# A change to a kernel

A Trainium2 kernel in raw Bass. Each change is traced through the code before it is run; then its result is given, and at the end why.

## The inputs

From the reference program:

~~~python
D_MODEL = 1024
BATCH = 1
SEQ = 1024
DEPTH = 1
D_POOL = D_MODEL
POOL_WINDOWS = (2, 4, 8, 16)
POOL_GROUPS = len(POOL_WINDOWS)
POOL_GROUP_WIDTH = D_POOL // POOL_GROUPS
D_SSM = D_MODEL
SSM_GROUP = 16
SSM_GROUPS = D_SSM // SSM_GROUP
SSM_STATE = 64
DT_MIN = 1e-3
DT_MAX = 1e-1
RMS_EPS = 1e-6
IN_SPLITS = (D_POOL, 2 * D_POOL, 2 * D_POOL + D_SSM, 2 * D_POOL + 2 * D_SSM,
             2 * D_POOL + 2 * D_SSM + D_MODEL)
IN_COLS = 2 * D_POOL + 2 * D_SSM + 2 * D_MODEL
kernel_name = 'hybrid_pool_s5_gated_block'
_drawn_inputs = setup_inputs
def setup_inputs(seed: int = 0) -> dict:
    key = jax.random.key(seed)
    ks = jax.random.split(key, 24)
    f32 = jnp.float32
    def nrm(k, shape, s):
        return jax.random.normal(k, shape, f32) * s
    G, P, H = SSM_GROUPS, SSM_STATE, SSM_GROUP
    n_idx = jnp.arange(P, dtype=f32)
    return {
        'x': nrm(ks[0], (BATCH, SEQ, D_MODEL), 1.0),
        'c': nrm(ks[1], (BATCH, D_MODEL), 1.0),
        'w_ada': nrm(ks[2], (DEPTH, D_MODEL, 3 * D_MODEL), 0.5 * D_MODEL ** -0.5),
        'b_ada': nrm(ks[3], (DEPTH, 3 * D_MODEL), 0.02),
        'norm_pre': 1.0 + nrm(ks[4], (DEPTH, D_MODEL), 0.02),
        'norm_post': 1.0 + nrm(ks[5], (DEPTH, D_MODEL), 0.02),
        'w_in': nrm(ks[6], (DEPTH, D_MODEL, IN_COLS), D_MODEL ** -0.5),
        'pool_w': nrm(ks[7], (DEPTH, POOL_GROUPS, POOL_GROUP_WIDTH, POOL_GROUP_WIDTH),
                      POOL_GROUP_WIDTH ** -0.5),
        'pool_scale': 1.0 + nrm(ks[8], (DEPTH, D_POOL), 0.02),
        'ssm_a_re': -0.5 + nrm(ks[9], (DEPTH, G, P), 0.01),
        'ssm_a_im': math.pi * n_idx + nrm(ks[10], (DEPTH, G, P), 0.01),
        'ssm_log_dt': jax.random.uniform(ks[11], (DEPTH, G), f32,
                                         math.log(DT_MIN), math.log(DT_MAX)),
        'ssm_b_re': nrm(ks[12], (DEPTH, G, P, H), (2 * H) ** -0.5),
        'ssm_b_im': nrm(ks[13], (DEPTH, G, P, H), (2 * H) ** -0.5),
        'ssm_c_re': nrm(ks[14], (DEPTH, G, H, P), P ** -0.5),
        'ssm_c_im': nrm(ks[15], (DEPTH, G, H, P), P ** -0.5),
        'ssm_d': nrm(ks[16], (DEPTH, G, H), 0.5),
        'glu_w': nrm(ks[17], (DEPTH, D_SSM, D_SSM), D_SSM ** -0.5),
        'glu_b': nrm(ks[18], (DEPTH, D_SSM), 0.02),
        'w_branch_pool': nrm(ks[19], (DEPTH, D_POOL, D_MODEL), D_POOL ** -0.5),
        'w_branch_ssm': nrm(ks[20], (DEPTH, D_SSM, D_MODEL), D_SSM ** -0.5),
        'w_out': nrm(ks[21], (DEPTH, D_MODEL, D_MODEL), D_MODEL ** -0.5),
    }
def setup_inputs(seed=0):
    import zlib
    import numpy as np
    out = dict(_drawn_inputs(seed))
    spreads = {}
    factors = {'norm_pre': 6.655,
     'norm_post': 22.46,
     'pool_scale': 25.821,
     'ssm_a_re': 64.0,
     'ssm_a_im': 43.256,
     'ssm_log_dt': 50.68,
     'ssm_b_re': 61.04,
     'ssm_b_im': 61.2,
     'ssm_c_re': 59.496,
     'ssm_c_im': 61.12,
     'glu_w': 6.216,
     'glu_b': 64.0}
    for name, (base, spread) in spreads.items():
        noise = np.random.default_rng([zlib.crc32(name.encode()), seed]).standard_normal(out[name].shape)
        drawn = base * np.exp(spread * noise) if base else spread * noise
        out[name] = __import__('jax').numpy.asarray(drawn.astype(out[name].dtype))
    for name, factor in factors.items():
        out[name] = (out[name] * factor).astype(out[name].dtype)
    return out
~~~

## The kernel

This version passes the check below. Parts that the changes do not touch are left out, as marked.

~~~python
from contextlib import ExitStack
import concourse.bass as bass
from concourse import mybir
from concourse.alu_op_type import AluOpType as ALU
ACT = mybir.ActivationFunctionType
F32 = mybir.dt.float32
F32R = mybir.dt.float32r
I32 = mybir.dt.int32
P = 128
D = 1024
KT = D // P
SEQ = 1024
CH = 8
# ... lines 14 to 21 left out
EPS = 1e-6
# ... lines 23 to 39 left out
USES, JOBS = list(FIRST), list(FIRST)
# ... lines 41 to 53 left out
JOB = {u: j for j, u in enumerate(JOBS)}
# ... lines 55 to 82 left out
def previous(p):
    if p == 4:
        return JOB[USES[0]]
# ... lines 86 to 88 left out
    return None if q < 0 else JOB[USES[q]]
# ... lines 90 to 106 left out
    def do(self, ins):
        self.did(ins)
        self.landed()
def build(nc, x, c_d, cols_d, consts_d, a_re_d, a_im_d, log_dt_d, bc_d, w_ada_d, wstream_d, pool_d, w_out_d, out):
    ctx = ExitStack()
    with ctx:
# ... lines 113 to 142 left out
        mod_out = at("mod_out", [P, 2, D], gt_at)
# ... lines 144 to 173 left out
        wo_raw = at("wo_raw", [P, KT, D], b_at)
        wo_lo = at("wo_lo", [P, KT, D], b_at, F32R)
        wo_hi_big = at("wo_hi", [P, KT, D], bop_at, F32R)
        wo_hi_first = [at(f"wo_hi{n}", [P, D], raw_at + o * TILE, F32R) for n, o in enumerate((2, 4, 1, 0))]
# ... lines 178 to 228 left out
        cols = new("cols", [P, 56])
# ... lines 230 to 233 left out
        gate_col = new("gate_col", [P, KT])
        glub = new("glub", [P, KT])
        r8 = new("r8", [P, KT, GB])
        stat = new("stat", [P, 6, 8])
        eye_c = at("eye_c", [P, GB, P + SG], cur[0])
        pw_raw = new("pw_raw", [P, 4, P])
        gate_row = at("gate_row", [P, D], cur[0])
        silu_row = at("silu_row", [P, D], cur[0])
# ... lines 242 to 245 left out
        npre, b_ada = cols[:, 0:8], cols[:, 8:32]
        npost, pscale, glu_b = cols[:, 32:40], cols[:, 40:48], cols[:, 48:56]
# ... lines 248 to 254 left out
        def bank_of(j, i):
# ... lines 256 to 258 left out
            if i == P2:
                return ps[1][:, HALF:D] if j else psb[:, 0:HALF]
            return ps[0][:, 0:HALF] if even else psb[:, HALF:D]
# ... lines 262 to 278 left out
        gate_d = scratch("gate_d", [D])
# ... lines 280 to 287 left out
        hi_done, mm_done = sem("hi_done"), sem("mm_done")
        job_out = two("job_out") + [sem("job_out2")]
        v_sums, par_in, xt_taken = sem("v_sums"), sem("par_in"), sem("xt_taken")
        c_in, silu_ready, mod_ready = sem("c_in"), sem("silu_ready"), sem("mod_ready")
# ... lines 292 to 328 left out
        gate_taken, gate_ready, gate_stored, row_in = (sem("gate_taken"), sem("gate_ready"),
# ... lines 330 to 335 left out
        o_sums, o_var, o_root, o_ready = sem("o_sums"), sem("o_var"), sem("o_root"), sem("o_ready")
        out_stored = two("out_stored")
        block = ctx.enter_context(nc.Block())
        def slot(u):
            return SLOT[JOB[u]]
        def evicted(u):
            return SLOT[:JOB[u] + 1].count(slot(u))
        x_view = x.rearrange("o (c t) d -> (o t) c d", t=CH)
        o_view = out.rearrange("o (c t) d -> (o t) c d", t=CH)
        def newton(steps, cols_, factor):
            tt, stt, ts = nc.vector.tensor_tensor, nc.vector.scalar_tensor_tensor, nc.vector.tensor_scalar
            var, root, r, t = stat[:, 1, cols_], stat[:, 2, cols_], stat[:, 3, cols_], stat[:, 4, cols_]
            steps.do(nc.vector.reciprocal(r, root))
            steps.do(tt(t, r, r, ALU.mult))
            steps.do(stt(t, t, -0.5, var, ALU.mult, ALU.mult))
            steps.do(stt(t, t, 1.5, r, ALU.add, ALU.mult))
            if factor != 1.0:
                steps.do(ts(t, t, factor, None, ALU.mult))
        MAGIC = 12582912.0
        par = {}
        off = c_at + 6 * TILE
        for nme in ["are", "aim", "ldt", "dt"]:
            par[nme] = at("par_" + nme, [P, G], off)[:, :]
# ... lines 359 to 367 left out
        for nme in ["f_re", "f_im", "den", "num", "t1", "t2"]:
            par[nme] = at("par_" + nme, [P, G], off)[:, :]
# ... lines 370 to 376 left out
        for nme in ["t3", "t4"]:
            par[nme] = at("par_" + nme, [P, G], off)[:, :]
# ... lines 379 to 384 left out
        def s5_steps(eng, steps):
            do, tt, ts = steps.do, eng.tensor_tensor, eng.tensor_scalar
# ... lines 387 to 399 left out
            return do, tt, ts, cmul, square
        def rounded(steps, out_, in_, scale):
            steps.do(nc.vector.tensor_scalar(out_, in_, scale, MAGIC, ALU.mult, ALU.add))
            steps.do(nc.vector.tensor_scalar(out_, out_, MAGIC, None, ALU.subtract))
        def exp(steps, out_, in_, width):
            do = steps.do
            tt, stt, ts = nc.vector.tensor_tensor, nc.vector.scalar_tensor_tensor, nc.vector.tensor_scalar
            k, r, p, q = (wide[z][:, 0:width] for z in ("k", "r", "p", "q"))
            do(ts(q, in_, -87.0, 88.0, ALU.max, ALU.min))
            rounded(steps, k, q, 1.4426950408889634)
            do(stt(r, k, -0.693359375, q, ALU.mult, ALU.add))
            do(stt(r, k, 2.12194440054690583e-4, r, ALU.mult, ALU.add))
            c = [1.0, 1 / 2, 1 / 6, 1 / 24, 1 / 120, 1 / 720]
            do(ts(p, r, 1 / 5040, None, ALU.mult))
            for a in reversed(c):
                do(stt(p, p, a, r, ALU.add, ALU.mult))
            do(ts(p, p, 1.0, None, ALU.add))
            do(ts(bits[:, 0:width], k, 127.0, 8388608.0, ALU.add, ALU.mult))
            do(tt(p, p, bits[:, 0:width].bitcast(F32), ALU.mult))
            do(stt(out_, in_, -87.0, p, ALU.is_ge, ALU.mult))
        def plain_angles(steps):
            do, tt, ts = steps.do, nc.vector.tensor_tensor, nc.vector.tensor_scalar
            exp(steps, par["dt"], par["ldt"], G)
            do(tt(wide["ang"][:, 0:G], par["aim"], par["dt"], ALU.mult))
            do(ts(wide["ang"][:, G:], wide["ang"][:, 0:G], float(CH), None, ALU.mult))
        def magnitudes(steps):
            do, tt, ts = steps.do, nc.vector.tensor_tensor, nc.vector.tensor_scalar
            do(ts(par["are"], par["are"], -1e-4, None, ALU.min))
            do(tt(wide["arg"][:, 0:G], par["are"], par["dt"], ALU.mult))
            do(ts(wide["arg"][:, G:], wide["arg"][:, 0:G], float(CH), None, ALU.mult))
            exp(steps, wide["mag"], wide["arg"], 2 * G)
            do(nc.vector.tensor_copy(r8[:, :, :].rearrange("p b g -> p (b g)"), wide["mag"][:, G:]))
        def reduced_angles(steps):
            do, stt = steps.do, nc.vector.scalar_tensor_tensor
            k, r, q = (wide[m] for m in ("k", "r", "q"))
            src = wide["ang"]
            for scale in (2048.0, 1.0):
                rounded(steps, k, src, 1.0 / (1.5707963267948966 * scale))
                for part in half_pi_parts():
                    do(stt(r, k, -part * scale, src, ALU.mult, ALU.add))
                    src = r
            rounded(steps, q, k, 0.25)
            do(stt(q, q, -4.0, k, ALU.mult, ALU.add))
        def sine(steps):
            do = steps.do
            tt, stt, ts = nc.vector.tensor_tensor, nc.vector.scalar_tensor_tensor, nc.vector.tensor_scalar
            r, p, z = (wide[m] for m in ("r", "p", "z"))
            do(tt(z, r, r, ALU.mult))
            do(ts(p, z, 1 / 362880, -1 / 5040, ALU.mult, ALU.add))
            do(tt(p, p, z, ALU.mult))
            do(stt(p, p, 1 / 120, z, ALU.add, ALU.mult))
            do(stt(p, p, -1 / 6, z, ALU.add, ALU.mult))
            do(stt(wide["sn"], p, 1.0, r, ALU.add, ALU.mult))
        def cosine(steps):
            do = steps.do
            tt, stt, ts = nc.vector.tensor_tensor, nc.vector.scalar_tensor_tensor, nc.vector.tensor_scalar
            k, r, p, q, z = (wide[m] for m in ("k", "r", "p", "q", "z"))
            do(ts(p, z, -1 / 3628800, 1 / 40320, ALU.mult, ALU.add))
            do(tt(p, p, z, ALU.mult))
            do(stt(p, p, -1 / 720, z, ALU.add, ALU.mult))
            do(stt(p, p, 1 / 24, z, ALU.add, ALU.mult))
            do(stt(p, p, -0.5, z, ALU.add, ALU.mult))
            do(ts(wide["cs"], p, 1.0, None, ALU.add))
            do(stt(p, q, -1.0, q, ALU.mult, ALU.max))
            do(ts(k, p, -1.0, 1.0, ALU.mult, ALU.add))
            do(ts(p, p, -1.0, 2.0, ALU.mult, ALU.add))
# ... lines 466 to 477 left out
        def factors(steps):
            do, tt, ts = steps.do, nc.vector.tensor_tensor, nc.vector.tensor_scalar
            are, aim = par["are"], par["aim"]
# ... lines 481 to 485 left out
            den, num, t1, t2 = par["den"], par["num"], par["t1"], par["t2"]
            do(tt(den, are, are, ALU.mult))
            do(tt(t1, aim, aim, ALU.mult))
            do(tt(den, den, t1, ALU.add))
            do(nc.vector.reciprocal(t2, den))
            do(ts(num, pr[:, :, 7], -1.0, None, ALU.add))
        def complex_factor(steps):
            do, tt, pi = steps.do, nc.vector.tensor_tensor, pw_im
            are, aim = par["are"], par["aim"]
            f_re, f_im, num = par["f_re"], par["f_im"], par["num"]
            t1, t2 = par["t1"], par["t2"]
            do(tt(f_re, num, are, ALU.mult))
            do(tt(t1, pi[:, :, 7], aim, ALU.mult))
            do(tt(f_re, f_re, t1, ALU.add))
            do(tt(f_re, f_re, t2, ALU.mult))
            do(tt(f_im, pi[:, :, 7], are, ALU.mult))
            do(tt(t1, num, aim, ALU.mult))
            do(tt(f_im, f_im, t1, ALU.subtract))
            do(tt(f_im, f_im, t2, ALU.mult))
        def powers(steps, *spans):
            do, tt, ts, cmul, square = s5_steps(nc.vector, steps)
# ... lines 507 to 513 left out
        def in_out_coefficients(steps):
            do, tt, ts, cmul, _ = s5_steps(nc.vector, steps)
            pr, pi, f_re, f_im = pw_re, pw_im, par["f_re"], par["f_im"]
# ... lines 517 to 519 left out
            ts(coef[:, :, 8:16], coef[:, :, 8:16], sign, -1.0, ALU.mult, ALU.mult).then_inc(coef_ready, 1)
        def rotations(steps):
            do, tt, ts, cmul, square = s5_steps(nc.gpsimd, steps)
            t1, t2 = par["t3"], par["t4"]
# ... lines 524 to 537 left out
        def store_out(sp, t, n=0, part=slice(0, D)):
            sp.wait_ge(o_ready, t + 1 + n)
            sp.dma_start(o_view[t][:, part], gt[t % 2][:, part]).then_inc(out_stored[t % 2], 16)
        @block.sync
        def _(sp):
            def load_w(p):
                if p >= 2:
                    sp.wait_ge(raw_free[p % 2], p // 2)
                sp.dma_start(raw[p % 2][:, :, :], wstream_d[HOST.index(USES[p])]).then_inc(raw_in[p % 2], 16)
            def pair_read(j):
                sp.wait_ge(pair_sum, 4 * j + 4)
                sp.wait_ge(pair_lo, W_POS[j, P4] + 1)
            def load_pair(j):
                if j == 0:
                    sp.wait_ge(mm_done, JOB[USES[2]] + 1)
                elif j == 1:
                    sp.wait_ge(coef_stored, 16)
                elif j == 2:
                    for s in range(2):
                        sp.wait_ge(raw_free[s], (len(FIRST) + 1 - s) // 2)
                else:
                    pair_read(j - 2)
                kind, a = PAIRS[j]
                for s in range(2):
                    sp.dma_start(pair_weights(j)[:, s, :, :], wstream_d[HOST.index((kind, a + s))]).then_inc(pair_in[j % 2], 16)
            def store_gs(n):
                sp.wait_ge(job_out[slot(("gs", n))], evicted(("gs", n)))
                sp.dma_start(gs_d[n], gt[n % 2][:, :]).then_inc(gs_stored[n % 2], 16)
            sp.dma_start(cols[:, :], cols_d).then_inc(cols_in, 16)
            for t in range(CH):
                sp.dma_start(x_tok[:, t, :], x_view[t]).then_inc(tile_in[t], 16)
                if t == 2:
                    sp.dma_start(par["are"], a_re_d).then_inc(par_in, 16)
                    sp.dma_start(par["aim"], a_im_d).then_inc(par_in, 16)
                    sp.dma_start(par["ldt"], log_dt_d).then_inc(par_in, 16)
                if t == 3:
                    sp.dma_start(silu_row[:, :], c_d).then_inc(c_in, 16)
                if t == 4:
                    sp.dma_start(consts[:, :], consts_d).then_inc(small_in, 16)
            for k in range(KT):
                if k in (1, 2, 3):
                    load_w(k - 1)
                for f in range(2):
                    sp.dma_start(ada[:, 2 * (k // 4) + f, :, k % 4, :],
                                 w_ada_d.rearrange("(s k) p m -> k p s m", s=2)[k][:, :, f * HALF:f * HALF + HALF]).then_inc(ada_in[k], 16)
            load_w(3)
            sp.wait_ge(h_done, KT)
            for k in range(4):
                sp.dma_start(b12_d[k], h_full[k][:, HALF:SEQ]).then_inc(b12_stored, 16)
            for n in range(4):
                load_w(n + 4)
                store_gs(n)
            load_w(8)
            store_gs(4)
            load_pair(0)
            store_gs(5)
            store_gs(6)
            sp.wait_ge(coef_ready, 2)
            sp.wait_ge(tabled, 1)
            sp.dma_start(coef_d.rearrange("b p f -> p b f"),
                         coef[:, :, :].rearrange("p (b g) f -> p b (g f)", g=GB)).then_inc(coef_stored, 16)
            def load_cf(b):
                sp.dma_start(cf[:, :, :], coef_d[b].rearrange("p (g f) -> p g f", f=CF)[:, :, 0:IO]).then_inc(coef_in, 16)
                sp.dma_start(bc[:, :, :, :], bc_d[b].rearrange("p (q g h) -> p q g h", q=5, h=SG)).then_inc(coef_in, 16)
            def load_cfp(e):
                for q in range(2):
                    half_p = slice(NS * q, NS * q + NS)
                    sp.dma_start(cfp[half_p, :, :], coef_d[2 * e + q][half_p, :].rearrange("p (g f) -> p g f", f=CF)[:, :, IO:CF]).then_inc(cfp_in, 16)
            def made(chunk):
                kind, b = chunk
                if kind == "cos":
# ... lines 609 to 646 left out
            sp.wait_ge(job_out[slot(("zs", 0))], evicted(("zs", 0)))
# ... lines 648 to 702 left out
            for m in range(KT):
# ... lines 704 to 719 left out
                if m == 1:
                    sp.wait_ge(job_out[slot(("zs", 7))], evicted(("zs", 7)))
# ... lines 722 to 733 left out
            sp.wait_ge(mm_done, JOB["pp", 7] + 1)
# ... lines 735 to 747 left out
            sp.wait_ge(job_out[slot(("pp", 7))], evicted(("pp", 7)))
            sp.wait_ge(in_lo_done, 3)
            load_gp(0)
            sp.dma_start(silu_row[:, :], c_d).then_inc(c_in, 16)
# ... lines 752 to 756 left out
            for n in range(KT):
                sp.wait_ge(job_out[slot(("bp", n))], evicted(("bp", n)))
# ... lines 759 to 762 left out
                if n == 0:
                    sp.wait_ge(silu_ready, 2)
# ... lines 765 to 782 left out
            sp.wait_ge(gate_ready, 1)
            sp.dma_start(gate_d.rearrange("(k p) -> p k", p=P), gate_col[:, :], allow_slow_non_contiguous=True).then_inc(gate_stored, 16)
            for n in range(KT):
                if n == 1:
                    sp.wait_ge(gate_stored, 16)
                    sp.dma_start(gate_row[:, :], gate_d.unsqueeze(0).broadcast_to((P, D))).then_inc(row_in, 16)
                if n + 3 < KT:
                    load_w(USE["bs", n + 3])
                sp.wait_ge(m_lo_done, n + 1)
                if n + 2 < KT:
                    sp.dma_start(rt[n % 2][:, :], m1_d[n + 2]).then_inc(reload_in[n % 2], 16)
                    sp.dma_start(gt[n % 2][:, :], gs_d[n + 2]).then_inc(g_in[n % 2], 16)
            for t in range(CH):
                if t >= 2:
                    store_out(sp, t - 2)
                sp.dma_start(rt[t % 2][:, :], x_view[t]).then_inc(reload_in[t % 2], 16)
            store_out(sp, CH - 2)
            store_out(sp, CH - 1, 0, slice(0, HALF))
            for s in range(2):
                sp.wait_ge(out_stored[s], 16 * (4 + s))
        @block.gpsimd
        def _(pool):
            steps = Steps(pool, pool_step)
            pool.wait_ge(angle_ready, 1)
            rotations(steps)
            pool.sem_inc(tabled, 1)
        @block.scalar
        def _(act):
            fn = nc.scalar.activation
            def split_hi(p):
                act.wait_ge(raw_in[p % 2], 16 * (p // 2) + 16)
                if p != 2 and previous(p) is not None:
                    act.wait_ge(mm_done, previous(p) + 1)
                fn((wx_hi if p == 2 else w_hi[p % 2])[:, :, :], raw[p % 2][:, :, :], ACT.Copy).then_inc(hi_done, 1)
            act.wait_ge(cols_in, 16)
            fn(stat[:, 5, 0:1], cols[:, 0:1], ACT.Silu)
            done = 0
            for half_, tiles in enumerate(X_TILES_ACT):
                for t in tiles:
                    act.wait_ge(tile_in[t], 16)
                    if done:
                        act.wait_ge(x_sums, done)
                    fn(gt[done % 2][:, :], x_tok[:, t, :], ACT.Square, accum_out=stat[:, 0, t:t + 1]).then_inc(x_sums, 1)
                    done += 1
                if half_ == 0:
                    act.wait_ge(c_in, 16)
                    fn(silu_row[:, :], silu_row[:, :], ACT.Silu).then_inc(silu_ready, 1)
                act.wait_ge(x_var, half_ + 1)
                cols4 = slice(4 * half_, 4 * half_ + 4)
                fn(stat[:, 2, cols4], stat[:, 1, cols4], ACT.Sqrt).then_inc(x_root, 1)
            fn(glub[:, :], glu_b, ACT.Copy, scale=0.5)
            def xt_out(k):
                act.wait_ge(xt_done, XT_ORDER.index(k) + 1)
                fn(h_full[k][:, :], xt[k][:, :], ACT.Copy).then_inc(xt_taken, 1)
            def h_of(k):
                if k < 2:
                    act.wait_ge(xt_done, XT_ORDER.index(k) + 1)
                    src = xt[k]
                else:
                    act.wait_ge(xt_taken, k - 1)
                    src = h_full[k]
                act.wait_ge(mod_ready, 2 * k + 2)
                fn(h_full[k][:, :], src[:, :], ACT.Identity, bias=s_col[:, k:k + 1],
                   scale=g_col[:, k:k + 1]).then_inc(h_ready, 1)
            def h_high(k):
                act.wait_ge(h_ready, k + 1)
                fn(hb(0, k), halves(h_full[k][:, :]), ACT.Copy).then_inc(h_hi_done, 1)
            split_hi(0)
            xt_out(2)
            h_of(0)
            h_high(0)
            xt_out(3)
            split_hi(1)
            h_of(1)
            xt_out(4)
            h_high(1)
            xt_out(5)
            for k in range(2, KT):
                h_of(k)
                h_high(k)
                if k in (2, 3):
                    xt_out(k + 4)
# ... lines 865 to 868 left out
            def evac(u, dst, func, **kw):
                act.wait_ge(mm_done, JOB[u] + 1)
                src = ps[slot(u)][:, :]
                if len(dst.shape) == 3:
                    src = src.rearrange("p (t c) -> p t c", c=NC)
                fn(dst, src, func, **kw).then_inc(job_out[slot(u)], 1)
# ... lines 875 to 878 left out
            for n in range(KT):
                if n >= 2:
                    act.wait_ge(gs_stored[n % 2], 16 * (n // 2))
                evac(("gs", n), gt[n % 2][:, :], ACT.Tanh, scale=0.5)
# ... lines 883 to 886 left out
                if n == 5:
                    act.wait_ge(coef_ready, 1)
                    fn(coef[:, :, 16:24], pw_re[:, :, 0:8], ACT.Copy, scale=sign)
                    fn(coef[:, :, 24:32], pw_im[:, :, 0:8], ACT.Copy, scale=-1.0).then_inc(coef_ready, 1)
# ... lines 891 to 895 left out
            def pair_high(j, i):
# ... lines 897 to 906 left out
                elif o >= 4:
                    act.wait_ge(mm_done, JOB[FIRST[-1 if o < 6 else -2]] + 1)
# ... lines 909 to 921 left out
            def copy_u2(j):
                act.wait_ge(st_done, S_POS[j, P6] + 1)
                fn(gt[1 - j % 2][:, HALF:D], bank_of(j, P6), ACT.Copy).then_inc(u2_copied, 1)
            def copy_p5(j):
# ... lines 926 to 928 left out
                fn(rt[1 - j % 2][:, HALF:D], bank_of(j, P5), ACT.Copy).then_inc(p5_copied, 1)
            def pair_func(j):
                return {"us": (ACT.Copy, 1.0), "gp": (ACT.Tanh, 0.5)}.get(PAIRS[j][0], (ACT.Silu, 1.0))
            def c21(j):
                func, scale = pair_func(j)
                act.wait_ge(st_done, S_POS[j, P4] + 1)
                fn(rt[1 - j % 2][:, 0:HALF], bank_of(j, P4), func, scale=scale).then_inc(c21_done, 1)
            def func_c22(j):
                if PAIRS[j][0] != "us":
                    func, scale = pair_func(j)
                    act.wait_ge(c22_done, j + 1)
                    fn(rt[1 - j % 2][:, HALF:D], rt[1 - j % 2][:, HALF:D], func, scale=scale).then_inc(func_done, 1)
            def func_c11_c12(j):
                if PAIRS[j][0] != "us":
                    func, scale = pair_func(j)
                    act.wait_ge(c11_done, j + 1)
                    act.wait_ge(c12_done, j + 1)
                    fn(gt[1 - j % 2][:, :], gt[1 - j % 2][:, :], func, scale=scale).then_inc(func_done, 1)
# ... lines 947 to 965 left out
            evac(("zs", 0), gt[0][:, :], ACT.Silu)
# ... lines 967 to 1004 left out
            def swap_x(m):
# ... lines 1006 to 1009 left out
                fn(sw2[NS:P, :], psa[0:NS, :], ACT.Copy, scale=-1.0).then_inc(swapped, 1)
            def swap_z(m):
                act.wait_ge(z_ready, m + 1)
                fn(sw[0:NS, :, :], st[NS:P, :, :], ACT.Copy)
                fn(sw[NS:P, :, :], st[0:NS, :, :], ACT.Copy, scale=-1.0).then_inc(swapped, 1)
# ... lines 1015 to 1023 left out
            def pool_high(m):
                i = m // 2
                act.wait_ge(pooled, m + 1)
                if i and m % 2 == 0:
                    act.wait_ge(mm_done, JOB["pp", m - 1] + 1)
                fn(pool_hi[:, m % 2, :].rearrange("p (t c) -> p t c", c=NC), (pb if i % 2 == 0 else pa)[:, :, 1:],
                   ACT.Copy).then_inc(pool_hi_done, 1)
            def in_high(n):
                act.wait_ge(job_out[slot(("pp", n))], evicted(("pp", n)))
# ... lines 1033 to 1035 left out
            for m in range(KT):
# ... lines 1037 to 1043 left out
                if m % 2 == 0:
                    act.wait_ge(pw_in, 16 * i + 16)
                    if i:
                        act.wait_ge(mm_done, JOB["pp", m - 1] + 1)
# ... lines 1048 to 1053 left out
                for u in FILL.get(m, ()):
# ... lines 1055 to 1059 left out
                    if u == ("zp", 7):
                        act.wait_ge(mm_done, JOB[u] + 1)
                        in_high(0)
                        in_high(1)
                    evac(u, dst, ACT.Silu)
# ... lines 1065 to 1077 left out
            act.wait_ge(c_in, 32)
            act.wait_ge(y_taken, KT)
            fn(psb[:, :], silu_row[:, :], ACT.Silu).then_inc(silu_ready, 1)
# ... lines 1081 to 1091 left out
            for n in range(KT):
                act.wait_ge(yz_done, KT)
                act.wait_ge(job_out[slot(("bp", 7))], evicted(("bp", 7)))
                if n >= 2:
                    act.wait_ge(gated, n - 1)
                evac(("gl", n), gt[n % 2][:, :], ACT.Tanh, scale=0.5, bias=glub[:, n:n + 1])
                split_hi(USE[("gl", n + 2) if n + 2 < KT else ("bs", n + 2 - KT)])
                act.wait_ge(gated, n + 1)
                fn(hb(0, n), halves(y_raw[:, n, :]), ACT.Copy).then_inc(in_hi_done, 1)
            def m_high(n):
                act.wait_ge(m_sum, n + 1)
                fn(m_hi[:, n, :], rt[n % 2][:, :], ACT.Copy).then_inc(m_hi_done, 1)
            def wo_high(n):
                act.wait_ge(tile_in[n], 16 * 2)
                fn(wo_hi[n], wo_raw[:, n, :], ACT.Copy).then_inc(in_hi_done, 1)
            for n in range(KT - 1):
                if n < KT - 2:
                    split_hi(USE["bs", n] + 2)
                m_high(n)
            act.wait_ge(raw_free[1], len(USES) // 2)
            act.wait_ge(raw_free[0], (len(USES) + 1) // 2)
            for n in range(4):
                wo_high(n)
            act.wait_ge(mm_done, JOB["bs", 7] + 1)
            wo_high(4)
            m_high(KT - 1)
            for n in range(5, KT):
                wo_high(n)
            for t in range(CH):
                if t:
                    act.wait_ge(o_sums, t)
                if t < CH - 1:
                    act.wait_ge(mm_done, JOB["out", t] + 1)
                    fn(squares[:, :], ps[slot(("out", t))][:, :], ACT.Square, accum_out=stat[:, 0, t:t + 1]).then_inc(o_sums, 1)
                else:
                    for f in range(2):
                        act.wait_ge(mm_done, JOB["out", t] + 1 + f)
                        fn(squares[:, f * HALF:f * HALF + HALF], ps[slot(("out", t))][:, f * HALF:f * HALF + HALF], ACT.Square,
                           accum_out=stat[:, 5 * f, t:t + 1]).then_inc(o_sums, 1)
                act.wait_ge(o_var, t + 1)
                fn(stat[:, 2, t:t + 1], stat[:, 1, t:t + 1], ACT.Sqrt).then_inc(o_root, 1)
            store_out(act, CH - 1, 1, slice(HALF, D))
        @block.vector
        def _(dve):
            tt, stt = nc.vector.tensor_tensor, nc.vector.scalar_tensor_tensor
            ts = nc.vector.tensor_scalar
            steps = Steps(dve, dve_step)
            do, did = steps.do, steps.did
            def split_lo(p):
                dve.wait_ge(hi_done, SPLIT[USES[p]] + 1)
                hi, lo = (wx_hi, wx_lo) if p == 2 else (w_hi[p % 2], w_lo[p % 2])
                tt(lo[:, :, :], raw[p % 2][:, :, :], hi[:, :, :].bitcast(F32), ALU.subtract).then_inc(raw_free[p % 2], 1)
            def row_sum(scratch_, row, acc):
                return stt(scratch_, row, 1.0, halves(silu_row[:, :]), ALU.mult, ALU.mult, accum_out=acc)
            def square_sum(t):
                dve.wait_ge(tile_in[t], 16)
                stt(rt[1][:, :], x_tok[:, t, :], 1.0, x_tok[:, t, :], ALU.mult, ALU.mult,
                    accum_out=stat[:, 0, t:t + 1]).then_inc(v_sums, 1)
            for half_ in range(2):
                cols4 = slice(4 * half_, 4 * half_ + 4)
                for t in X_TILES_DVE[half_]:
                    if half_:
                        dve.wait_ge(v_sums, half_)
                    square_sum(t)
                if half_ == 0:
                    dve.wait_ge(par_in, 16 * 3)
                    plain_angles(steps)
                dve.wait_ge(v_sums, half_ + 1)
                dve.wait_ge(x_sums, 3 * half_ + 3)
                ts(stat[:, 1, cols4], stat[:, 0, cols4], 1.0 / D, EPS, ALU.mult, ALU.add).then_inc(x_var, 1)
                dve.wait_ge(x_root, half_ + 1)
                newton(steps, cols4, 1.0)
                dve.wait_ge(small_in, 16)
                for t in range(4 * half_, 4 * half_ + 4):
                    ts(diag[:, t, :], ident, stat[:, 4, t:t + 1], None, ALU.mult).then_inc(x_scaled, 1)
                if half_ == 0:
                    dve.wait_ge(silu_ready, 1)
                    dve.wait_ge(cols_in, 16)
                    do(ts(g_col[:, :], b_ada[:, KT:2 * KT], 1.0, None, ALU.add))
            def scale_sum(k):
                dve.wait_ge(ada_in[k], 32)
                rows = ada[:, 2 * (k // 4):2 * (k // 4) + 2, :, k % 4, :]
                row_sum(halves(mod_out[:, 0, :]), rows[:, :, 1, :], mod_acc[:, KT + k:KT + k + 1]).then_inc(mod_acc_done, 1)
            def shift_sum(k):
                rows = ada[:, 2 * (k // 4):2 * (k // 4) + 2, :, k % 4, :]
                row_sum(halves(mod_out[:, 1, :]), rows[:, :, 0, :], mod_acc[:, k:k + 1]).then_inc(mod_acc_done, 1)
                dve.wait_ge(mod_acc_done, 2 * k + 2)
                stt(g_col[:, k:k + 1], mod_acc[:, KT + k:KT + k + 1], g_col[:, k:k + 1], npre[:, k:k + 1],
                    ALU.add, ALU.mult).then_inc(mod_ready, 1)
                tt(s_col[:, k:k + 1], mod_acc[:, k:k + 1], b_ada[:, k:k + 1], ALU.add).then_inc(mod_ready, 1)
            def split_h(k):
                dve.wait_ge(h_hi_done, k + 1)
                tt(hb(1, k), halves(h_full[k][:, :]), hb(0, k).bitcast(F32), ALU.subtract).then_inc(h_done, 1)
            for k in range(KT):
                scale_sum(k)
                if k == 1:
                    split_h(0)
                shift_sum(k)
                if k > 1:
                    split_h(k - 1)
                if k < 2:
                    split_lo(k)
                if k == 3:
                    split_lo(2)
            split_h(KT - 1)
            reduced_angles(steps)
            sine(steps)
            split_lo(3)
            cosine(steps)
            cos_sin(steps)
            split_lo(4)
            magnitudes(steps)
            dve.wait_ge(angle_ready, 1)
            factors(steps)
            split_lo(5)
            complex_factor(steps)
            powers(steps, (6, 7, 7, 1), (4, 6, 6, 2))
            split_lo(6)
            powers(steps, (0, 4, 4, 4))
            in_out_coefficients(steps)
            def t_sums(k):
                b11, b12 = h_full[k][:, 0:HALF], h_full[k][:, HALF:SEQ]
                b21, b22 = h_full[k + 4][:, 0:HALF], h_full[k + 4][:, HALF:SEQ]
                t1, t2, t3, t4 = (t_f[:, k, n, :] for n in range(4))
                tt(t1, b12, b11, ALU.subtract).then_inc(t_made, 1)
# ... lines 1217 to 1224 left out
            dve.wait_ge(mm_done, JOB[USES[2]] + 1)
# ... lines 1226 to 1269 left out
            def in_weights(b):
# ... lines 1271 to 1275 left out
                did(ts(eye_c[:, :, P:P + SG], bc[:, 2, :, :], sign, None, ALU.mult))
# ... lines 1277 to 1302 left out
            def pair_slot(j, i):
# ... lines 1304 to 1306 left out
                elif o >= 4:
                    dve.wait_ge(mm_done, JOB[FIRST[-1 if o < 6 else -2]] + 1)
# ... lines 1309 to 1330 left out
            def c22(j):
                dve.wait_ge(st_done, S_POS[j, P7] + 1)
                dve.wait_ge(p5_copied, j + 1)
                tt(rt[1 - j % 2][:, HALF:D], rt[1 - j % 2][:, HALF:D], bank_of(j, P7), ALU.add).then_inc(c22_done, 1)
# ... lines 1335 to 1338 left out
            def c12(j):
                dve.wait_ge(st_done, S_POS[j, P3] + 1)
                dve.wait_ge(u2_copied, j + 1)
                tt(gt[1 - j % 2][:, HALF:D], gt[1 - j % 2][:, HALF:D], bank_of(j, P3), ALU.add).then_inc(c12_done, 1)
# ... lines 1343 to 1417 left out
            def pooling(m, behind_first=None):
                i = m // 2
                dve.wait_ge(job_out[slot(("up", m))], evicted(("up", m)))
# ... lines 1421 to 1431 left out
                did(stt(o[:, :, 1:], s[:, :, 1:], 1.0 / WINDOWS[i], pu[:, :, 1:], ALU.mult, ALU.subtract))
# ... lines 1433 to 1440 left out
            def yp_out(n):
                dve.wait_ge(mm_done, JOB["pp", n] + 1)
# ... lines 1443 to 1447 left out
                else:
                    dve.wait_ge(job_out[slot(("zp", n))], evicted(("zp", n)))
                stt(zp_t[n], ps[slot(("pp", n))][:, :], pscale[:, n:n + 1], zp_t[n],
                    ALU.mult, ALU.mult).then_inc(job_out[slot(("pp", n))], 1)
# ... lines 1452 to 1486 left out
            def m1_out(n):
                dve.wait_ge(gp_in, 16 * n + 16)
                dve.wait_ge(mm_done, JOB["bp", n] + 1)
                if n >= 2:
                    dve.wait_ge(m1_stored[n % 2], 16 * (n // 2))
                stt(rt[n % 2][:, :], gt[0][:, :], 1.0, ps[slot(("bp", n))][:, :], ALU.add, ALU.mult).then_inc(job_out[slot(("bp", n))], 1)
            def gate_sum(n):
# ... lines 1494 to 1497 left out
                stt(psa[:, :], raw[p % 2][:, :, :].rearrange("p k m -> p (k m)"), 1.0, psb[:, :], ALU.mult, ALU.mult,
                    accum_out=mod_acc[:, n % 2:n % 2 + 1]).then_inc(raw_free[p % 2], 1)
                dve.wait_ge(raw_free[p % 2], p // 2 + 1)
                stt(gate_col[:, n:n + 1], mod_acc[:, n % 2:n % 2 + 1], b_ada[:, n + 16:n + 17],
                    npost[:, n:n + 1], ALU.add, ALU.mult).then_inc(gate_taken, 1)
            def y_low(n):
                dve.wait_ge(in_hi_done, KT + n + 1)
                tt(y_lo[:, n, :], y_raw[:, n, :], y_hi[:, n, :].bitcast(F32), ALU.subtract).then_inc(in_lo_done, 1)
            def yz(n):
                dve.wait_ge(zs_in[n % 2], 16 * (n // 2) + 16)
                dve.wait_ge(in_lo_done, KT + n + 1)
                stt(y_raw[:, n, :], zs_t[n % 2][:, :], 0.5, y_raw[:, n, :], ALU.mult, ALU.mult).then_inc(yz_done, 1)
            for n in range(KT):
                split_lo(USE[("bp", n + 1) if n + 1 < KT else ("gl", 0)])
                if n == 0:
                    scans(KT - 1)
                    rotate_out(KT - 1)
                if n in range(1, 5):
                    y_low(2 * n - 2)
                    y_low(2 * n - 1)
                if n:
                    yz(n - 1)
                m1_out(n)
            split_lo(USE["gl", 1])
            yz(KT - 1)
            dve.wait_ge(yz_done, KT)
            for n in range(KT):
                if n == 0:
                    dve.wait_ge(silu_ready, 2)
                gate_sum(n)
                dve.wait_ge(job_out[slot(("gl", n))], evicted(("gl", n)))
                stt(y_raw[:, n, :], gt[n % 2][:, :], 1.0, y_raw[:, n, :], ALU.add, ALU.mult).then_inc(gated, 1)
                split_lo(USE[("gl", n + 2) if n + 2 < KT else ("bs", n + 2 - KT)])
                dve.wait_ge(in_hi_done, 2 * KT + n + 1)
                dve.wait_ge(gated, n + 1)
                tt(hb(1, n), halves(y_raw[:, n, :]), hb(0, n).bitcast(F32), ALU.subtract).then_inc(in_lo_done, 1)
            dve.wait_ge(gate_taken, KT)
            ts(gate_col[:, :], gate_col[:, :], 0.5, None, ALU.mult).then_inc(gate_ready, 1)
            def wo_low(n):
                dve.wait_ge(in_hi_done, 3 * KT + n + 1)
                tt(wo_lo[:, n, :], wo_raw[:, n, :], wo_hi[n].bitcast(F32), ALU.subtract).then_inc(in_lo_done, 1)
            def merge(n):
                q, last = n % 2, n == KT - 1
                if last:
                    for t in range(4):
                        wo_low(t)
                dve.wait_ge(g_in[q], 16 * (n // 2) + 16)
                dve.wait_ge(mm_done, JOB["bs", n] + 1)
                stt(gt[q][:, :], gt[q][:, :], 1.0, ps[slot(("bs", n))][:, :], ALU.add, ALU.mult).then_inc(job_out[slot(("bs", n))], 1)
                dve.wait_ge(job_out[slot(("bs", n))], evicted(("bs", n)))
                dve.wait_ge(reload_in[q], 16 * (n // 2) + 16)
                tt(rt[q][:, :], gt[q][:, :], rt[q][:, :], ALU.add).then_inc(m_sum, 1)
                if last:
                    wo_low(4)
                dve.wait_ge(m_hi_done, n + 1)
                tt(m_lo[:, n, :], rt[q][:, :], m_hi[:, n, :].bitcast(F32), ALU.subtract).then_inc(m_lo_done, 1)
            for n in range(KT):
                if n < KT - 2:
                    split_lo(USE["bs", n] + 2)
                merge(n)
            for n in range(5, KT):
                wo_low(n)
            dve.wait_ge(row_in, 16)
            for t in range(CH):
                one = slice(t, t + 1)
                last = t == CH - 1
                u = ("out", t)
                bank, g, r = ps[slot(u)], gt[t % 2], rt[t % 2]
                if t >= 2:
                    dve.wait_ge(out_stored[t % 2], 16 * (t // 2))
                if not last:
                    dve.wait_ge(o_sums, t + 1)
                    ts(stat[:, 1, one], stat[:, 0, one], 0.25 / D, EPS, ALU.mult, ALU.add).then_inc(o_var, 1)
                    tt(g[:, :], bank[:, :], gate_row[:, :], ALU.mult).then_inc(job_out[slot(u)], 1)
                    parts = [slice(0, D)]
                else:
                    parts = [slice(0, HALF), slice(HALF, D)]
                    for n, part in enumerate(parts):
                        dve.wait_ge(o_sums, t + 1 + n)
                        if n == 0:
                            do(ts(stat[:, 0, one], stat[:, 0, one], 0.25 / D, EPS, ALU.mult, ALU.add))
                        else:
                            stt(stat[:, 1, one], stat[:, 5, one], 0.25 / D, stat[:, 0, one], ALU.mult, ALU.add).then_inc(o_var, 1)
                        tt(g[:, part], bank[:, part], gate_row[:, part], ALU.mult).then_inc(job_out[slot(u)], 1)
                dve.wait_ge(o_root, t + 1)
                newton(steps, one, 1.0)
                dve.wait_ge(job_out[slot(u)], evicted(u) + len(parts) - 1)
                dve.wait_ge(reload_in[t % 2], 16 * (5 + t // 2))
                for part in parts:
                    stt(g[:, part], g[:, part], stat[:, 4, one], r[:, part], ALU.mult, ALU.add).then_inc(o_ready, 1)
        @block.tensor
        def _(pe):
            mm = nc.tensor.matmul
            h = tuple(lambda k, f, q=q: bop[:, 2 * (k // 4) + f, q, k % 4, :] for q in range(2))
            def plain(hi, lo):
                return tuple(lambda k, f, x=x: x[:, k, f * HALF:f * HALF + HALF] for x in (hi, lo))
            def k_step(u, k, x_hi, x_lo, order=range(KT)):
                p = USE[u]
                hi, lo = (wx_hi, wx_lo) if p == 2 else (w_hi[p % 2], w_lo[p % 2])
                for q, (a, b) in enumerate(((hi, x_hi), (hi, x_lo), (lo, x_hi))):
                    for f in range(2):
                        last = mm(ps[slot(u)][:, f * HALF:f * HALF + HALF], a[:, k, :], b(k, f),
                                  start=k == order[0] and q == 0, stop=k == order[-1] and q == 2)
                return last
            def begin(u):
                pe.wait_ge(raw_free[USE[u] % 2], USE[u] // 2 + 1)
                if evicted(u) > 1:
                    pe.wait_ge(job_out[slot(u)], evicted(u) - 1)
            def product(u, xs, split=None, between=None):
                begin(u)
                for k in range(KT):
                    if between is not None and k == 6:
                        between()
                    if split is not None:
                        pe.wait_ge(in_lo_done, split + k + 1)
                    last = k_step(u, k, *xs)
                last.then_inc(mm_done, 1)
            def transposed(k, tiles):
# ... lines 1616 to 1624 left out
            def step(n, k):
# ... lines 1626 to 1634 left out
                if k == KT - 1:
                    last.then_inc(mm_done, 1)
# ... lines 1637 to 1653 left out
            def part_a(chunk):
# ... lines 1655 to 1662 left out
                for g in range(GB):
                    vg = v[:, g, :, :].rearrange("p j h -> p (j h)")
                    bank, at_ = turned[g]
                    last = mm(bank[:, at_:at_ + P + SG], vg, eye_c[:, g, :], start=True, stop=True)
                last.then_inc(a_done, 1)
            def half_product(j, i):
                o = ring_slot(j, i)
                pe.wait_ge(pair_lo, W_POS[j, i] + 1)
                if i == P1:
                    if j == 0:
                        pe.wait_ge(job_out[0], SLOT[:len(FIRST)].count(0))
                    elif j >= 2:
                        pe.wait_ge(c21_done, j - 1)
                elif i == P2:
                    if j == 1:
                        pe.wait_ge(job_out[1], SLOT[:len(FIRST)].count(1))
# ... lines 1679 to 1682 left out
                elif i == P5:
                    if j >= 2:
                        pe.wait_ge(c12_done, j - 1)
                    else:
                        pe.wait_ge(job_out[j], SLOT[:len(FIRST)].count(j))
# ... lines 1688 to 1693 left out
                bank = bank_of(j, i)
                adds = i in (P6, P7, P4, P3)
                wide_b = {P1: 0, P2: 2, P3: 3}.get(i)
                for k in range(4):
# ... lines 1698 to 1704 left out
                    for q, (a, b) in enumerate(((a_hi, b_hi), (a_hi, b_lo), (a_lo, b_hi))):
                        last = mm(bank, a, b, start=k == 0 and q == 0 and not adds, stop=k == 3 and q == 2,
# ... lines 1707 to 1733 left out
            last.then_inc(mm_done, 1)
# ... lines 1735 to 1757 left out
            def pool_product(n):
                u = ("pp", n)
                q = n % 2
                pe.wait_ge(job_out[slot(u)], evicted(u) - 1)
                for k in range(2):
                    for p, (a, b) in enumerate(((pw_hi, pool_hi), (pw_hi, pool_lo), (pw_lo, pool_hi))):
                        for f in range(2):
                            last = mm(ps[slot(u)][:, f * HALF:f * HALF + HALF], a[:, 2 * q + k, :],
                                      b[:, k, f * HALF:f * HALF + HALF],
                                      start=k == 0 and p == 0, stop=k == 1 and p == 2)
                last.then_inc(mm_done, 1)
# ... lines 1769 to 1804 left out
            def out_tile(t, k, f, first, final):
                for q, (a, b) in enumerate(((m_hi, wo_hi[k]), (m_hi, wo_lo[:, k, :]), (m_lo, wo_hi[k]))):
                    ins = mm(ps[slot(("out", t))][:, f * HALF:f * HALF + HALF], a[:, k, t * P:t * P + P],
                             b[:, f * HALF:f * HALF + HALF], start=first and q == 0, stop=final and q == 2)
                return ins
            for t in range(CH):
                pe.wait_ge(job_out[slot(("out", t))], evicted(("out", t)) - 1)
                if t < CH - 1:
# ... lines 1813 to 1818 left out
                    ins.then_inc(mm_done, 1)
                else:
                    for f in range(2):
                        for k in range(KT):
                            ins = out_tile(t, k, f, k == 0, k == KT - 1)
                        ins.then_inc(mm_done, 1)
def kernel(x, c, w_ada, b_ada, norm_pre, norm_post, w_in, pool_w, pool_scale,
# ... lines 1826 to 1835 left out
    ada = np.asarray(w_ada[0]).T.reshape(3 * KT, P, D)
# ... lines 1837 to 1854 left out
    cols = np.concatenate([column(v) for v in (norm_pre[0], b_ada[0], norm_post[0], pool_scale[0],
# ... lines 1856 to 1874 left out
    arrays = {
        "x": x, "c": np.broadcast_to(np.asarray(c[0]), (P, D)), "cols": cols, "consts": consts,
# ... lines 1877 to 1884 left out
    args.append(nc.dram_tensor("out", (1, SEQ, D), F32, kind="ExternalOutput").ap())
# ... lines 1886 to 1888 left out
~~~

## The check

Each version is built for the chip and then run in the instruction-level simulator with its race detector on. The run must end, and the outputs must be finite and agree with the reference within bounds. A version can fail by a data race, a semaphore race, a deadlock, NaN or inf, wrong values, a read of memory that it has not written, or a refusal by the build. The simulator fills memory that was never written with NaN and refuses most reads of bytes that still belong to an earlier tile.

## Change 1, to the kernel above

~~~diff
--- before.py
+++ after.py
@@ -1129,7 +1129,11 @@
                         fn(squares[:, f * HALF:f * HALF + HALF], ps[slot(("out", t))][:, f * HALF:f * HALF + HALF], ACT.Square,
                            accum_out=stat[:, 5 * f, t:t + 1]).then_inc(o_sums, 1)
                 act.wait_ge(o_var, t + 1)
-                fn(stat[:, 2, t:t + 1], stat[:, 1, t:t + 1], ACT.Sqrt).then_inc(o_root, 1)
+                if t < CH - 1:
+                    fn(stat[:, 2, t:t + 1], stat[:, 1, t:t + 1], ACT.Sqrt).then_inc(o_root, 1)
+                else:
+                    act.wait_ge(o_sums, t + 2)
+                    fn(stat[:, 2, t:t + 1], stat[:, 5, t:t + 1], ACT.Sqrt, scale=0.25 / D, bias=stat[:, 0, t:t + 1]).then_inc(o_root, 1)
             store_out(act, CH - 1, 1, slice(HALF, D))
         @block.vector
         def _(dve):
@@ -1532,7 +1536,7 @@
                 dve.wait_ge(gated, n + 1)
                 tt(hb(1, n), halves(y_raw[:, n, :]), hb(0, n).bitcast(F32), ALU.subtract).then_inc(in_lo_done, 1)
             dve.wait_ge(gate_taken, KT)
-            ts(gate_col[:, :], gate_col[:, :], 0.5, None, ALU.mult).then_inc(gate_ready, 1)
+            ts(gate_col[:, :], gate_col[:, :], -0.25, None, ALU.mult).then_inc(gate_ready, 1)
             def wo_low(n):
                 dve.wait_ge(in_hi_done, 3 * KT + n + 1)
                 tt(wo_lo[:, n, :], wo_raw[:, n, :], wo_hi[n].bitcast(F32), ALU.subtract).then_inc(in_lo_done, 1)
@@ -1573,14 +1577,19 @@
                 else:
                     parts = [slice(0, HALF), slice(HALF, D)]
                     for n, part in enumerate(parts):
+                        dve.wait_ge(mm_done, JOB[u] + 1 + n)
+                        tt(g[:, part], bank[:, part], gate_row[:, part], ALU.mult).then_inc(job_out[slot(u)], 1)
                         dve.wait_ge(o_sums, t + 1 + n)
                         if n == 0:
-                            do(ts(stat[:, 0, one], stat[:, 0, one], 0.25 / D, EPS, ALU.mult, ALU.add))
+                            ts(stat[:, 0, one], stat[:, 0, one], 0.25 / D, EPS, ALU.mult, ALU.add).then_inc(o_var, 1)
+                            dve.wait_ge(o_var, t + 1)
                         else:
-                            stt(stat[:, 1, one], stat[:, 5, one], 0.25 / D, stat[:, 0, one], ALU.mult, ALU.add).then_inc(o_var, 1)
-                        tt(g[:, part], bank[:, part], gate_row[:, part], ALU.mult).then_inc(job_out[slot(u)], 1)
+                            do(stt(stat[:, 1, one], stat[:, 5, one], 0.25 / D, stat[:, 0, one], ALU.mult, ALU.add))
                 dve.wait_ge(o_root, t + 1)
-                newton(steps, one, 1.0)
+                var, root, r0, w = (stat[:, q, one] for q in (1, 2, 3, 4))
+                do(nc.vector.reciprocal(r0, root))
+                do(stt(w, r0, var, r0, ALU.mult, ALU.mult))
+                do(stt(w, w, -3.0, r0, ALU.add, ALU.mult))
                 dve.wait_ge(job_out[slot(u)], evicted(u) + len(parts) - 1)
                 dve.wait_ge(reload_in[t % 2], 16 * (5 + t // 2))
                 for part in parts:
~~~

### Trace

1. The diff, hunk by hunk.
 - ACT, output loop: for t = 7 the Sqrt reads `stat[:, 5, 7]` with scale 0.25/D and bias `stat[:, 0, 7]`, after an added wait for `o_sums` 9. For t < 7 it is unchanged.
 - DVE, `gate_col`: the factor goes from 0.5 to -0.25.
 - DVE, t = 7: each half gets a wait on `mm_done`, and the `tt` that reads `bank[:, part]` moves ahead of the `o_sums` wait. `o_var` now rises with the n = 0 `ts`, and the variance `stt` becomes a `do`.
 - DVE, all t: `newton(steps, one, 1.0)` becomes three operations on `stat` rows 1 to 4.

2. Semaphore counts on the ACT side. Tiles 0 to 6 give `o_sums` one increment each, which makes 7, and the two halves of tile 7 make 8 and 9. The added wait at t = 7 is `t + 2` = 9, and both increments come from Squares already issued ahead of it on ACT. `o_var` gets 7 increments from tiles 0 to 6 and one from the n = 0 `ts`, so ACT's wait for 8 is met. DVE's n = 0 `ts` needs only `o_sums` 8, which the first Square supplies. Does DVE need ACT's root before it can raise `o_var`? No: `dve.wait_ge(o_root, t + 1)` stands after both halves. No cycle arises.

3. Who wrote the operands of the new Sqrt? `stat[:, 5, 7]` is the `accum_out` of the f = 1 Square (5 * f = 5), and `o_sums` 9 covers it. `stat[:, 0, 7]` is written by the f = 0 Square, then rewritten in place by DVE's `ts` after `o_sums` 8, and `o_var` 8 covers the rewrite. The value is 0.25/D * sum1 + (0.25/D * sum0 + EPS), which is the same variance that DVE forms in `stat[:, 1, 7]`. A `[P, 1]` bias with an immediate scale is a legal ACTIVATE form. DVE's `stt` only reads rows 0 and 5 while ACT reads them, and it writes row 1, which ACT no longer reads at t = 7. These SBUF accesses are ordered.

4. Does the new algebra agree for every tile? The removed `newton` gave t = (1.5 - 0.5 v r^2) r. The new lines give w = r0 * v * r0 and then w = (w - 3) r0, which is -2 times the old result. They stand after the if/else, so tiles 0, 3 and 7 all use them. `gate_col` is -0.25 against 0.5, a factor of -0.5, and it reaches `gate_row` through `gate_d` and the broadcast. The product is (-2)(-0.5) = 1. `x` is added as `r[:, part]` after the multiply, so it is not scaled. The first-phase calls `newton(steps, cols4, 1.0)` stay as they were and do not use the gate. The signs and scales match.

5. Are the three new operations safe back to back? Each goes through `do`, which is `did` and then `landed`. The `reciprocal` writes row 3, the first `stt` reads rows 3 and 1, and the last reads rows 4 and 3 and writes row 4. For t = 7 row 1 comes from a `do`. For t < 7 it comes from the `ts` that raised `o_var`, and ACT's Sqrt behind `o_var` raised `o_root`, for which DVE waited. The read of row 1 is therefore behind the write.

6. The moved `tt` as a consumer of matmul data. At t = 7, PE raises `mm_done` once after half 0 and once after half 1. The waits `JOB[u] + 1 + n` are `JOB[u] + 1` and `JOB[u] + 2`, the same values that ACT uses for f = 0 and f = 1. Each DVE read follows the last matmul into its half. `HALF` is 512 fp32, or 2 KiB, one bank per half, so PE writing half 1 is in another bank than the reads of half 0. `g` = `gt[1]` is free because `out_stored[1]` reached 16 * 3 = 48. `job_out` still rises twice, matching `evicted(u) + len(parts) - 1`.

7. The moved `tt` against its neighbour on ACT. ACT at t = 7, f = 0 runs `act.wait_ge(mm_done, JOB["out", t] + 1)` and then a Square reading `ps[slot(("out", t))][:, 0:HALF]`. DVE runs `dve.wait_ge(mm_done, JOB[u] + 1 + n)` and then `tt(g[:, part], bank[:, part], ...)` over the same 128 partitions and the same bank. Formerly `dve.wait_ge(o_sums, t + 1 + n)` stood ahead of this `tt`, so ACT's Square had completed; now that wait is behind it. Is there another ordering? ACT's last wait on DVE before this Square is `o_var` 7, from tile 6. DVE's last waits on ACT are `o_sums` 7 and `o_root` 7, also from tile 6. Neither orders the two tile-7 reads.

8. Does a pair of reads matter? The Trainium skill's PSUM page says that any two different engines on one bank and 32-partition quadrant at the same time raise a collision, ScalarE read against VectorE read included, and that the colliding readers mostly get wrong data. The hardware does not arbitrate. How likely is the overlap? Half 0 of tile 7 takes PE 8 * 3 = 24 matmuls of 512 columns. ACT and DVE have only short work left from tile 6, so both are likely to be released by the same `mm_done` increment, and both stream 512 columns.

9. Half 1 for comparison. DVE reaches its n = 1 `tt` after `o_sums` 8 and its own `o_var` wait, then `mm_done` at `JOB[u] + 2`. ACT's f = 1 Square waits for the same value. `o_sums` 9 is again waited for only after the `tt`, so the second bank has the same unordered pair. Tiles 0 to 6 keep the `o_sums` wait ahead of their `tt` and stay clean.

10. Weighing. The algebra, the counts and the SBUF handoffs of `stat` hold, and no wait lacks its increments. The remaining fault is the pair of unordered PSUM accesses by ACT and DVE in both banks of the last output tile, released together by one semaphore. The data is only read, so the forecast depends on the conflict rule covering read against read, as the skill's PSUM page states. The expected first failure is a PSUM bank conflict at t = 7, half 0.

Verdict before the run: it fails with a data race (chance of passing: 33 in 100).

### Result

The version failed with a data race.

~~~text
PsumBankConflict: PSUM bank conflict (core 0): Activation READ(ps0) and the earlier DVE READ(ps0) both use PSUM bank 2, partitions 0-31, and nothing orders them: the earlier instruction is DVE instruction #874 and engine Activation is only synchronized with DVE instructions through #868.
Prior Instruction I-4100 : DVE TensorTensor wait:S[mm_done]>=60 out=[dt.float32@gt1_59_set:[[1024, 128], [1, 512]]] in=[dt.float32@ps0_set:[[1024, 128], [1, 512]], dt.float32@gate_row_143_set:[[1024, 128], [1, 512]]] op=AluOpType.mult  update:S[job_out0]++1
Current Instruction I-2260 : ACT Activation wait:S[mm_done]>=60 out=[dt.float32@squares_57_set:[[1024, 128], [1, 512]], dt.float32@stat_140_set+7:[[48, 128], [1, 1]]] in=[dt.float32@ps0_set:[[1024, 128], [1, 512]], 0, 1, 0] func=ActivationFunctionType.Square  update:S[o_sums]++1
~~~

## Trying a fix

Step 7 found it: I-4100 (`tt`) and I-2260 (Square) both wait only `mm_done` 60 before reading `ps0`, bank 2. Step 9 finds the same for half 1. Waiting for `o_sums` before each `tt` orders both pairs without delaying the Squares that lead to the root.

~~~diff
--- before.py
+++ after.py
@@ -1579,6 +1579,6 @@
                     for n, part in enumerate(parts):
                         dve.wait_ge(mm_done, JOB[u] + 1 + n)
+                        dve.wait_ge(o_sums, t + 1 + n)
                         tt(g[:, part], bank[:, part], gate_row[:, part], ALU.mult).then_inc(job_out[slot(u)], 1)
-                        dve.wait_ge(o_sums, t + 1 + n)
                         if n == 0:
                             ts(stat[:, 0, one], stat[:, 0, one], 0.25 / D, EPS, ALU.mult, ALU.add).then_inc(o_var, 1)
~~~

`o_sums` 8 and 9 complete the two Squares before DVE reads their banks, while each `tt` keeps its place ahead of the variance work. No count changes: `o_var` still reaches 8, and ACT's Squares do not depend on tile 7 work from DVE, so no cycle arises. The remaining risk is a second fault hidden behind the stop, in the shortened Newton steps or the Sqrt with a bias column; both agree on paper. Chance of passing: 90 in 100.

The patched version passed the check.

The pass confirms that no bank conflict remains in either half of tile 7, and that the outputs computed with the three root operations and the Sqrt with a bias column agree with the reference within bounds; the patched version was not run on a chip. The patch cures the fault. It gives up each `tt`'s overlap with the Square of its own half. The `mm_done` wait ahead of each `tt` is now redundant, since `o_sums` implies it.

## Why change 1 failed

The Trainium skill's PSUM page decides the case: two engines must not use one bank and quadrant at once, and ScalarE read against VectorE read is included. Before the change `dve.wait_ge(o_sums, t + 1 + n)` kept each `tt` behind the Square of its half. On the chip an overlap raises the collision error and mostly corrupts the reads. That outcome was not run here.

The trace in hindsight. Step 7 decided it and holds: it found only tile-6 synchronization in both directions. Step 8 supplied the rule that two reads also collide, and the result settles the doubt in step 10 whether read against read counts. Step 9's pair in half 1 is closed in the patched version by `o_sums` 9 ahead of that `tt`. The counts of steps 2 and 6 and the factors of step 4 hold on recounting. Step 8's estimate that the streams overlap is a guess about timing; the message shows missing order, not measured overlap.

To carry over. When a PSUM access is moved ahead of a semaphore wait, check whether that wait also kept it apart from another engine's access, read or write, to the same bank and quadrant, since a matmul wait that two engines share orders each of them only after the matmul.
